# A change to a kernel

A Trainium2 kernel in raw Bass for eight cores. Each change is traced through the code before it is run; then its result is given, and at the end why.

## The inputs

From the reference program:

~~~python
D_MODEL = 1024
BATCH = 16
SEQ = 2048
DEPTH = 1
MEM_LEN = 256
A_HEADS = 8
A_HEAD_DIM = 64
A_WIDTH = A_HEADS * A_HEAD_DIM
MOBA_BLOCK = 256
MOBA_TOPK = 3
Q_BLOCK = 128
G_HEADS = 4
G_WIDTH = D_MODEL - A_WIDTH
G_HEAD_V = G_WIDTH // G_HEADS
G_KEY_WIDTH = G_WIDTH // 2
G_HEAD_K = G_KEY_WIDTH // G_HEADS
G_GATE_RANK = 16
G_GATE_NORM = 16.0
G_CHUNK = 64
MIX_WIDTH = A_WIDTH + G_WIDTH
IN_SPLITS = (A_WIDTH, A_WIDTH, A_WIDTH, G_KEY_WIDTH, G_KEY_WIDTH, G_WIDTH, G_GATE_RANK, G_WIDTH)
IN_COLS = 3 * A_WIDTH + 2 * G_KEY_WIDTH + G_WIDTH + G_GATE_RANK + G_WIDTH
X_HEADS = 4
X_HEAD_DIM = D_MODEL // X_HEADS
D_FF = 4 * D_MODEL
RP_BUCKETS = 32
RP_MAX_DIST = 128
EPS = 1e-6
def setup_inputs(seed: int = 0) -> dict:
    key = jax.random.key(seed)
    ks = jax.random.split(key, 20)
    def nrm(k, shape, scale):
        return jax.random.normal(k, shape, jnp.float32) * scale
    def gain(k, shape):
        return 1.0 + 0.05 * jax.random.normal(k, shape, jnp.float32)
    L = DEPTH
    return {
        "x": nrm(ks[0], (BATCH, SEQ, D_MODEL), 1.0),
        "mem": nrm(ks[1], (BATCH, MEM_LEN, D_MODEL), 1.0),
        "rp_table": nrm(ks[2], (RP_BUCKETS, A_HEADS), 0.5),
        "norm_mix": gain(ks[3], (L, D_MODEL)),
        "w_in": nrm(ks[4], (L, D_MODEL, IN_COLS), D_MODEL ** -0.5),
        "w_gate_up": nrm(ks[5], (L, G_GATE_RANK, G_KEY_WIDTH), G_GATE_RANK ** -0.5),
        "b_gate": nrm(ks[6], (L, G_KEY_WIDTH), 0.1),
        "g_norm": gain(ks[7], (L, G_HEAD_V)),
        "w_out": nrm(ks[8], (L, MIX_WIDTH, D_MODEL), MIX_WIDTH ** -0.5),
        "norm_xattn": gain(ks[9], (L, D_MODEL)),
        "norm_mem": gain(ks[10], (L, D_MODEL)),
        "w_xq": nrm(ks[11], (L, D_MODEL, D_MODEL), D_MODEL ** -0.5),
        "w_xkv": nrm(ks[12], (L, D_MODEL, 2 * D_MODEL), D_MODEL ** -0.5),
        "w_xo": nrm(ks[13], (L, D_MODEL, D_MODEL), D_MODEL ** -0.5),
        "norm_mlp": gain(ks[14], (L, D_MODEL)),
        "w_up": nrm(ks[15], (L, D_MODEL, D_FF), D_MODEL ** -0.5),
        "w_down": nrm(ks[16], (L, D_FF, D_MODEL), D_FF ** -0.5),
        "norm_final": gain(ks[17], (D_MODEL,)),
    }
~~~

## The kernel

This version passes the check below. Parts that the changes do not touch are left out, as marked.

~~~python
import math
from contextlib import ExitStack
from dataclasses import dataclass
import numpy as np
import concourse.bass as bass
import concourse.mybir as mybir
from concourse.bass_utils import run_bass_kernel_spmd
F32 = mybir.dt.float32
BF16 = mybir.dt.bfloat16
AF = mybir.ActivationFunctionType
ALU = mybir.AluOpType
AXL = mybir.AxisListType
D = 1024
MEM = 256
IN_COLS = 3088
DFF = 4096
EPS = 1e-6
NCORES = 8
NT = 16
NG = 4
G = 512
TT = 4
HA, HC = 0, 1
@dataclass
class Job:
# ... lines 26 to 29 left out
    t: int = 0
    c: int = 0
    h: int = 0
    b: int = 0
    free: tuple = ()
    w: int = -1
    keep: bool = False
    src: str = ""
    dst: int = 0
    col: int = 0
    at: int = 0
    xn: int = 0
class Plan:
    def __init__(self):
        self.jobs = []
        self.count = {}
        self.bank_free = {b: () for b in range(8)}
        self.freed_at = {b: b - 8 for b in range(8)}
        self.slabs = []
        self.slab_end = {}
        self.fresh = set()
        self.known = {}
        self.uses = {}
        self.x_loads = 0
        self.x_last = 0
    def n_of(self, kind):
        return self.count.get(kind, 0)
    def add(self, kind, bank=None, frees=None, w=-1, **kw):
        n = self.n_of(kind)
        self.count[kind] = n + 1
        j = Job(kind, n, w=w, **kw)
        if bank is not None:
            j.b = bank
            j.free = self.bank_free[bank]
            assert j.free is not None, (kind, n, bank)
            self.bank_free[bank] = None
            if frees is not None:
                self.release(bank, *[(name, n + 1) for name in frees])
        if w >= 0:
            self.slab_end[w] = (kind + ".pe", n + 1)
            if w in self.fresh:
                self.fresh.discard(w)
                j.keep = True
        self.jobs.append(j)
        return j
    def release(self, bank, *events):
        self.bank_free[bank] = tuple(events)
        self.freed_at[bank] = len(self.jobs)
    def pool(self):
        return min((b for b in range(6) if self.bank_free[b] is not None), key=lambda b: self.freed_at[b])
    def slab(self, name, c0):
        n = len(self.slabs)
        key = (name, c0)
        uses = self.uses.get(key, 0)
        self.uses[key] = uses + 1
        if name == "w_xkv":
            self.slabs.append((key, -1, False))
            return n
        row = self.known.setdefault(key, len(self.known))
        at = row % 2 + (1 if name == "w_in" else 0)
        self.slabs.append((key, row if uses > at else -1, uses == at))
        if uses == at:
            self.fresh.add(n)
        return n
class Filler:
    def __init__(self, att, na, lin, nl, total):
        self.att, self.lin = att, lin
        self.na, self.nl = na, nl
        self.total = total
        self.da = self.dl = 0
        self.sa = self.sl = 0.0
        self.busy = False
    def slot(self, wa, wl):
        self.sa += wa
        self.sl += wl
        if self.total is None:
            return
        while self.dl < self.nl and self.dl < self.nl * self.sl / (0.95 * self.total[1]) - 1e-9:
            self.busy = next(self.lin)
            self.dl += 1
        while self.da < self.na and self.da < self.na * self.sa / (0.98 * self.total[0]) - 1e-9:
            next(self.att)
            self.da += 1
    def settle(self):
        while self.busy:
            self.busy = next(self.lin)
            self.dl += 1
    def end_attention(self):
        for _ in self.att:
            pass
        self.da = self.na
    def end(self):
        self.end_attention()
        for _ in self.lin:
            pass
        self.dl = self.nl
        self.busy = False
        return self.sa, self.sl
def make_plan(nseq):
    first = arrange(nseq, {})
    return arrange(nseq, first.totals)
def arrange(nseq, totals):
    P = Plan()
    P.totals = {}
    ngrp = nseq * NG
    def norm1(src, s, g, t):
        j = P.add("norm1", src=src, s=s, g=g, t=t)
        if src in ("op", "xo"):
            j.at = P.n_of(src)
        elif src != "first":
            P.x_loads += 1
            j.at = 16 * P.x_loads
            j.xn = P.x_last
            P.x_last = j.n + 1
        return j
    def norm2(gain, dst, t):
        P.add("norm2", bank=P.pool(), frees=("norm2.dve",), c=gain, dst=dst, col=t * 128)
    def project_qkv(i, slot):
        s, g = divmod(i, NG)
        a = dict(s=s, g=g)
        hn = P.n_of("norm2")
        w = P.slab("w_in", 0)
        for cb in range(4):
            P.add("qp", bank=P.pool(), frees=("qp.act", "qp.dve"), w=w, c=cb, xn=hn, **a)
            slot(0, 1)
            if cb == 1:
                yield
        w = P.slab("w_in", 512)
        for cb in range(4):
            P.add("kp", bank=P.pool(), frees=("kp.act", "kp.dve"), w=w, c=cb, **a)
            slot(0, 1)
        w = P.slab("w_in", 1024)
        for t in range(4):
            P.add("vp", bank=P.pool(), frees=("vp.act",), w=w, t=t, **a)
            if g >= 2 and t == 1:
                j = P.add("gate", bank=P.pool(), **a)
                P.release(j.b, ("gm.dve", 2 * j.n + 2))
            slot(0, 1)
        yield
        if g >= 2:
            P.add("mt", bank=P.pool(), frees=("mt.act",), **a)
    def project_rest(i, between, slot):
        s, g = divmod(i, NG)
        a = dict(s=s, g=g)
        P.add("lr", bank=P.pool(), frees=("lr.act",), **a)
        w = P.slab("w_in", 1536)
        for cb in range(4):
            P.add("gp", bank=P.pool(), w=w, c=cb, **a)
            P.release(P.jobs[-1].b, ("gp.act" if cb < 2 else "gp.dve", 2 * i + cb % 2 + 1))
            between()
            slot()
        w = P.slab("w_in", 2048)
        for t in range(4):
            P.add("vg", bank=P.pool(), w=w, t=t, **a)
            P.release(P.jobs[-1].b, ("vg.act" if t % 2 == 0 else "vg.dve", 2 * i + t // 2 + 1))
            between()
            slot()
        w = P.slab("w_in", 2576)
        for cb in range(4):
            P.add("rp", bank=P.pool(), frees=("rp.act",), w=w, c=cb, **a)
# ... lines 190 to 195 left out
        def score(idx):
            h, kt = iters[idx]
            i0 = kt - 4 * g
            c = max(0, i0) * 128
            b = P.pool()
            P.add("qk", bank=b, h=h, t=kt, c=c, **a)
            j = P.add("ex", h=h, t=kt, c=c, b=b, col=i0, **a)
            if i0 >= -1:
                P.count["t5"] = P.n_of("t5") + 1
                j.at = P.n_of("t5")
            P.release(b, ("ex.act", j.n + 1))
        def head_out():
            if heads:
                h, last = heads.pop()
                P.add("ho", h=h, b=6 + h % 2, at=last, **a)
                P.release(6 + h % 2, ("ho.dve", P.n_of("ho")))
# ... lines 212 to 227 left out
    def linear(i, norms):
        s, g = divmod(i, NG)
        a = [dict(s=s, g=g, t=t) for t in range(4)]
        def gates(t):
            P.add("ga", bank=P.pool(), frees=("ga.act",), **a[t])
        def sums(t):
            P.add("gb", bank=P.pool(), frees=("gb.act",), **a[t])
# ... lines 235 to 238 left out
        for t in range(4):
# ... lines 240 to 253 left out
            P.add("gr", **a[t])
            P.add("gs", **a[t])
            yield False
            P.add("gn", b=ob, **a[t])
            P.release(ob, ("gn.dve", P.n_of("gn")))
            yield False
            P.add("gf", bank=P.pool(), frees=("gf.dve",), **a[t])
            if norms:
                norm1("x", (i + 1) // NG, (i + 1) % NG, t)
                yield True
                yield True
                norm2(0, HA, t)
            yield False
    def filler(i):
        norms = 0 < i < ngrp - 1
        if i >= ngrp:
            return Filler(iter(()), 0, iter(()), 0, totals.get(i))
        return Filler(attention(i), 8 * (4 * (i % NG) + 4) + 2, linear(i, norms), 2 + 4 * (9 if norms else 7), totals.get(i))
    def memory_kv(s, slot, between):
        hn = P.n_of("norm2")
        for c in range(4):
            w = P.slab("w_xkv", c * 512)
            if c < 2:
                for cb in range(4):
# ... lines 278 to 280 left out
                    slot(0.5, 0.5)
                    between(c * 4 + cb)
            else:
                for mt in range(2):
                    n = P.n_of("vx")
                    P.add("vx", bank=P.pool(), w=w, s=s, t=mt, c=c - 2)
                    P.release(P.jobs[-1].b, ("vx.act" if mt % 2 == 0 else "vx.dve", n // 2 + 1))
                    slot(1, 1)
    def cross(ci, slot, late):
        b = dict(s=ci // NG, g=ci % NG)
        w = P.slab("w_xq", 0)
        def xq(h):
            hn = P.n_of("norm2")
            for c2 in range(2):
                P.add("xq", bank=P.pool(), frees=("xq.act",), w=w, h=h, c=c2, xn=hn if h == 0 else 0, **b)
                slot(1, 1)
        if late:
            early = [P.add("xa", bank=P.pool(), w=w, c=c2, xn=P.n_of("norm2"), **b) for c2 in range(2)]
            norm2(1, HC, 3)
            for j in early:
                P.add("xq", w=w, c=j.c, b=j.b, xn=P.n_of("norm2"), col=384, **b)
                P.release(j.b, ("xq.act", P.n_of("xq")))
        else:
            xq(0)
        slot(0.5, 0)
        for h in range(4):
            for mt in range(2):
                P.add("xs", bank=P.pool(), frees=("xs.act",), h=h, c=mt, **b)
            if h + 1 < 4:
                if h + 1 == 2:
                    w = P.slab("w_xq", 512)
                xq(h + 1)
            else:
                slot(2, 1)
            P.add("xl", bank=P.pool(), frees=("xln.act",), h=h, **b)
            for c2 in range(2):
                P.add("xv", bank=P.pool(), frees=("xv.dve",), h=h, c=c2, **b)
            slot(1, 1)
    def residual(kind, ws, ci, gain):
        b = dict(s=ci // NG, g=ci % NG)
        for t in range(TT):
            for c in range(2):
                P.add(kind, bank=P.pool(), frees=(kind + ".dve",), w=ws[c], t=t, c=c, **b)
                if t == 3:
                    norm2(gain, HC, 1 + c)
                if c:
                    if t == 2:
                        norm2(gain, HC, 0)
                    norm1(kind, b["s"], b["g"], t)
                yield t
    def up(ci, q, slot):
        b = dict(s=ci // NG, g=ci % NG, h=q)
        hn = P.n_of("norm2")
        for c in range(2):
            w = P.slab("w_up", q * 1024 + c * 512)
            early = []
            if q == 0 and c == 0:
                for cb in range(3):
                    early.append(P.add("ua", bank=P.pool(), w=w, c=cb, xn=hn, **b))
                    slot(0, 0)
                norm2(2, HC, 3)
            for cb in range(4):
                if cb < len(early):
                    P.add("up", w=w, c=c * 4 + cb, b=early[cb].b, xn=hn + 1, col=384, **b)
                    P.release(early[cb].b, ("up.act", P.n_of("up")))
                    slot(1, 1)
                else:
                    P.add("up", bank=P.pool(), frees=("up.act",), w=w, c=c * 4 + cb, xn=P.n_of("norm2") if q == 0 and c == 0 else 0, **b)
                    slot(1, 1)
    def down(ci, q, slot):
        b = dict(s=ci // NG, g=ci % NG, h=q)
        for c in range(2):
            w = P.slab("w_down", (q, c))
            for t in range(TT):
                P.add("dn", bank=P.pool(), frees=("dn.dve",), w=w, c=c, t=t, **b)
                slot(1, 1)
                if q == 3 and c == 1 and t:
                    P.add("fin", s=b["s"], g=b["g"], t=t - 1)
    def last_fin(ci):
        P.add("fin", s=ci // NG, g=ci % NG, t=TT - 1)
        if ci + 1 < ngrp - 1:
            P.add("xload", s=(ci + 1) // NG, g=(ci + 1) % NG)
    def nothing(*_):
        pass
# ... lines 365 to 374 left out
    for i in range(ngrp + 1):
        ci = i - 1
# ... lines 377 to 385 left out
                P.totals[0] = f.end()
            for _ in steps:
                pass
        else:
            last_fin(i - 2)
        f = filler(i)
        waits = []
        if ci >= 0:
            ws = (P.slab("w_out", 0), P.slab("w_out", 512))
            for _ in residual("op", ws, ci, 1):
                pass
            waits = [3]
        else:
            for mt in range(2):
                norm2(3, HC, mt)
        def between():
            if waits:
                norm2(1, HC, waits.pop(0))
        if i < ngrp:
            project_rest(i, between, (lambda: f.slot(1, 0)) if ci < 0 else (lambda: f.slot(0.5, 0)))
        if i == ngrp - 1:
            for t in range(3):
                P.add("xpre", t=t, at=P.x_last)
        if ci < 0:
            def next_norm(k):
                if k % 2 == 1:
                    norm2(0, HA, k // 2)
                else:
                    norm1("x", 0, 1, k // 2)
            memory_kv(0, f.slot, next_norm)
            f.end_attention()
            continue
        cross(ci, f.slot, bool(waits))
        f.settle()
        ws = (P.slab("w_xo", 0), P.slab("w_xo", 512))
        for t in residual("xo", ws, ci, 2):
            f.slot(2 if t < 2 else 0, 0)
        kv = i < ngrp and i % NG == 0
        for q in range(4):
            if kv and q == 3:
                f.settle()
                for mt in range(2):
                    norm1("mem", i // NG, 0, mt)
                up(ci, q, lambda wa, wl: f.slot(wa, 0))
                for mt in range(2):
                    norm2(3, HC, mt)
            else:
                up(ci, q, f.slot)
# ... lines 434 to 436 left out
        P.totals[i] = f.end()
# ... lines 438 to 441 left out
def build(nseq=2, T=2048):
    P = make_plan(nseq)
    nc = bass.Bass("TRN2", target_bir_lowering=False)
    def dt(name, shape, dtype=F32, kind="ExternalInput"):
        return nc.dram_tensor(name, shape, dtype, kind=kind).ap()
# ... lines 447 to 465 left out
    def slab_view(name, c0):
        if name == "w_down":
            q, c = c0
            return w_down_d.rearrange("(q k p) n -> p q k n", k=8, p=128)[:, q, :, c * 512:(c + 1) * 512]
        return dram_w[name].rearrange("(k p) c -> p k c", p=128)[:, :, c0:c0 + 512]
    with ExitStack() as st:
        def sb(name, shape, dtype):
            return st.enter_context(nc.sbuf_tensor("sb_" + name, shape, dtype))
        S = {}
        for name in (
                "norm2.pe qp.pe kp.pe vp.pe gp.pe vg.pe lr.pe rp.pe gate.pe mt.pe qk.pe pv.pe ga.pe gb.pe gk.pe gc.pe gd.pe "
                "ge.pe gf.pe kx.pe vx.pe op.pe xq.pe xs.pe xl.pe xv.pe xo.pe up.pe dn.pe "
                "ssq.act lnv.act rstd.act qp.act kp.act vp.act gp.act vg.act lr.act ga.act sp.act rp.act mt.act "
                "ex.act hln.act ho.act gb.act gk.act gd.act gln.act gr.act gs.act kx.act vx.act xq.act xs.act xln.act xl.act "
                "up.act fsq.act fln.act fr.act "
                "const.dve t5c.dve start.dve xn.dve norm2.dve qp.dve kp.dve ks.dve gp.dve vg.dve gm.dve top.dve "
                "gate.dve t5.dve ho.dve gq.dve gc.dve gr.dve gn.dve ge.dve gf.dve kx.dve vx.dve op.dve xv.dve xo.dve up.dve "
                "dn.dve fin.dve "
                "cst blk aug wgl mask t5in gfin xt w0 w1 w2 k0 k1 k2 out0 out1 out2 out3 x1_0 x1_1 x1_2 x1_3").split():
            S[name] = st.enter_context(nc.semaphore(name.replace(".", "_")))
        cst = sb("cst", [128, 448], F32)
        ident_f = cst[:, 0:128]
        triU = cst[:, 128:256]
        causal = cst[:, 256:384]
        pbias = cst[:, 384:448]
        ident_b = sb("ident_b", [128, 128], BF16)
        ones_b = sb("ones_b", [128, 128], BF16)
        KTx = sb("KTx", [128, 8, T], BF16)
        VA = sb("VA", [128, NT, 4, 192], BF16)
# ... lines 495 to 497 left out
        gains = [vecs[:, 8 * i:8 * i + 8] for i in range(4)]
# ... lines 499 to 505 left out
        stat = sb("stat", [128, 48], F32)
        fstat = sb("fstat", [128, 12], F32)
        xt = sb("xt", [128, D], F32)
        xn = sb("xn", [128, 2, D], BF16)
        hAC = sb("hAC", [128, 2, 8, G], BF16)
# ... lines 511 to 515 left out
        QKG = sb("QKG", [128, 4, G], BF16)
        QGT, KGT = QKG[:, 0:2, :], QKG[:, 2:4, :]
# ... lines 518 to 521 left out
        PT = sb("PT", [128, 3, G], BF16)
# ... lines 523 to 543 left out
        vx = sb("vx", [128, 2, D], BF16)
# ... lines 545 to 548 left out
        pb = [st.enter_context(nc.psum_tensor("pbank%d" % i, [128, 512], F32)) for i in range(8)]
        pbh = [pb[i][:, :].bitcast(BF16) for i in range(8)]
        def pe_program(e):
            e.wait_ge(S["cst"], 32)
            e.wait_ge(S["const.dve"], 1)
            for j in P.jobs:
                for name, value in j.free:
                    e.wait_ge(S[name], value)
                bank = pb[j.b]
                wk = wsl[:, j.w % 3]
                gi = j.s * NG + j.g
                tsl = slice(j.t * 128, (j.t + 1) * 128)
                if j.w >= 0:
                    e.wait_ge(S["w%d" % (j.w % 3)], 16 * (j.w // 3 + 1))
                if j.kind == "norm2":
                    e.wait_ge(S["xn.dve"], j.n + 1)
                    for k in range(8):
                        i = e.transpose(pbh[j.b][:, k * 128:(k + 1) * 128], xn[:, j.n % 2, k * 128:(k + 1) * 128], ident_b[:])
                    i.then_inc(S["norm2.pe"], 1)
                elif j.kind in ("qp", "kp", "gp", "rp"):
                    if j.kind == "qp":
                        e.wait_ge(S["norm2.dve"], j.xn)
                    for k in range(8):
                        i = e.matmul(bank[:, :], wk[:, k, j.c * 128:(j.c + 1) * 128], hAC[:, HA, k, :], start=k == 0, stop=k == 7)
                    i.then_inc(S[j.kind + ".pe"], 1)
                elif j.kind in ("vp", "vg"):
                    for k in range(8):
                        i = e.matmul(bank[:, :], hAC[:, HA, k, tsl], wk[:, k, :], start=k == 0, stop=k == 7)
                    i.then_inc(S[j.kind + ".pe"], 1)
                elif j.kind == "lr":
                    if j.n == 0:
                        e.wait_ge(S["wgl"], 16)
                    for k in range(8):
                        i = e.matmul(bank[0:16, :], wglr[:, k, :], hAC[:, HA, k, :], start=k == 0, stop=k == 7)
                    i.then_inc(S["lr.pe"], 1)
                elif j.kind == "gate":
                    e.wait_ge(S["qp.act"], 4 * (gi + 1))
                    e.wait_ge(S["qp.dve"], 4 * (gi + 1))
                    e.wait_ge(S["ks.dve"], j.n + 1)
                    for t in range(4):
# ... lines 589 to 597 left out
                elif j.kind == "qk":
                    if j.h == 0 and j.t == 0:
                        e.wait_ge(S["qp.act"], 4 * (gi + 1))
                        e.wait_ge(S["qp.dve"], 4 * (gi + 1))
                        e.wait_ge(S["kp.act"], 4 * (gi + 1))
                        e.wait_ge(S["kp.dve"], 4 * (gi + 1))
# ... lines 604 to 609 left out
                    e.matmul(bank[:, j.c:512], KTx[0:73, j.h, tsl], QTx[0:73, j.h, j.c:512],
                             start=True, stop=True).then_inc(S["qk.pe"], 1)
                elif j.kind == "pv":
                    if j.h == 0 and j.t == 0:
# ... lines 614 to 619 left out
                elif j.kind == "ga":
# ... lines 621 to 623 left out
                    if j.n == 0:
                        e.wait_ge(S["aug"], 32)
                    e.matmul(bank[:, 0:256], glrT[0:17, tsl], w_aug[0:17, :], start=True, stop=True).then_inc(S["ga.pe"], 1)
                elif j.kind == "gb":
                    e.wait_ge(S["sp.act"], j.n + 1)
# ... lines 629 to 665 left out
                elif j.kind == "kx":
                    if j.c == 0:
                        e.wait_ge(S["norm2.dve"], j.xn)
                    for k in range(8):
                        i = e.matmul(bank[:, 0:256], wk[:, k, (j.c % 4) * 128:(j.c % 4 + 1) * 128], hAC[:, HC, k, 0:256],
                                     start=k == 0, stop=k == 7)
                    i.then_inc(S["kx.pe"], 1)
                elif j.kind == "vx":
                    for k in range(8):
                        i = e.matmul(bank[:, :], hAC[:, HC, k, tsl], wk[:, k, :], start=k == 0, stop=k == 7)
                    i.then_inc(S["vx.pe"], 1)
                elif j.kind == "op":
                    for k in range(8):
                        if j.t == 0 and j.c == 0:
                            if k < 4:
                                e.wait_ge(S["ho.dve"], gi * 8 + 2 * k + 2)
                            elif k == 4:
                                e.wait_ge(S["gf.dve"], (gi + 1) * 4)
                        i = e.matmul(bank[:, :], mixT[:, k, tsl], wk[:, k, :], start=k == 0, stop=k == 7)
                    i.then_inc(S["op.pe"], 1)
                elif j.kind in ("xa", "xq"):
                    if j.xn:
                        e.wait_ge(S["norm2.dve"], j.xn)
                    cb = (j.h % 2) * 2 + j.c
                    c0, c1 = (0, 384) if j.kind == "xa" else (j.col, 512)
                    for k in range(8):
                        i = e.matmul(bank[:, c0:c1], wk[:, k, cb * 128:(cb + 1) * 128], hAC[:, HC, k, c0:c1],
                                     start=k == 0, stop=k == 7)
                    if j.kind == "xq":
                        i.then_inc(S["xq.pe"], 1)
                elif j.kind == "xs":
                    e.wait_ge(S["xq.act"], 2 * (j.n // 2 + 1))
                    if j.h == 0 and j.g == 0:
                        e.wait_ge(S["kx.act"], 4 * (j.s + 1))
# ... lines 700 to 709 left out
                elif j.kind == "xv":
                    if j.h == 0 and j.g == 0:
                        e.wait_ge(S["vx.act"], 2 * (j.s + 1))
                        e.wait_ge(S["vx.dve"], 2 * (j.s + 1))
                    c0 = (2 * j.h + j.c) * 128
                    for mt in range(2):
                        i = e.matmul(bank[:, :], vx[:, mt, c0:c0 + 128], PTx[:, mt, :], start=mt == 0, stop=mt == 1)
                    i.then_inc(S["xv.pe"], 1)
                elif j.kind == "xo":
                    for k in range(8):
                        if j.t == 0 and j.c == 0:
                            e.wait_ge(S["xv.dve"], 8 * gi + k + 1)
                        i = e.matmul(bank[:, :], big[:, k, tsl], wk[:, k, :], start=k == 0, stop=k == 7)
                    i.then_inc(S["xo.pe"], 1)
                elif j.kind in ("ua", "up"):
                    if j.xn:
                        e.wait_ge(S["norm2.dve"], j.xn)
                    cb = j.c % 4
                    c0, c1 = (0, 384) if j.kind == "ua" else (j.col, 512)
# ... lines 729 to 731 left out
                    if j.kind == "up":
                        i.then_inc(S["up.pe"], 1)
                elif j.kind == "dn":
                    for k in range(8):
                        if j.t == 0 and j.c == 0:
                            e.wait_ge(S["up.dve"], j.n // 8 * 8 + k + 1)
                        i = e.matmul(bank[:, :], big[:, k, tsl], wk[:, k, :], start=k == 0, stop=k == 7)
                    i.then_inc(S["dn.pe"], 1)
        def act_program(e):
            for j in P.jobs:
                bank = pb[j.b]
                gi = j.s * NG + j.g
                if j.kind == "norm1":
                    sl = 3 * (j.n % 16)
                    ssq, lnv, rs = stat[:, sl:sl + 1], stat[:, sl + 1:sl + 2], stat[:, sl + 2:sl + 3]
                    if j.src in ("op", "xo"):
                        e.wait_ge(S[j.src + ".dve"], j.at)
                        src = x1[:, j.t, :]
                    elif j.src == "first":
                        e.wait_ge(S["x1_%d" % j.t], 16)
                        src = x1[:, j.t, :]
                    else:
                        e.wait_ge(S["xt"], j.at)
                        src = xt[:, :]
                    if j.n >= 2:
                        e.wait_ge(S["norm2.pe"], j.n - 1)
                    e.activation(xn[:, j.n % 2, :], src, AF.Square, accum_out=ssq).then_inc(S["ssq.act"], 1)
                    e.wait_ge(S["ssq.act"], j.n + 1)
                    e.activation(lnv, ssq, AF.Ln, bias=EPS, scale=1.0 / D).then_inc(S["lnv.act"], 1)
                    e.wait_ge(S["lnv.act"], j.n + 1)
                    e.activation(rs, lnv, AF.Exp, scale=-0.5).then_inc(S["rstd.act"], 1)
                elif j.kind == "qp":
                    if j.n == 0:
                        e.wait_ge(S["start.dve"], 1)
                    e.wait_ge(S["qp.pe"], j.n + 1)
                    e.activation(QTx[0:64, 2 * j.c, :], bank[0:64, :], AF.Copy, scale=0.125).then_inc(S["qp.act"], 1)
                elif j.kind == "kp":
                    e.wait_ge(S["kp.pe"], j.n + 1)
# ... lines 770 to 787 left out
                elif j.kind == "rp":
                    e.wait_ge(S["rp.pe"], j.n + 1)
                    e.activation(mixT[:, 4 + j.c, :], bank[:, :], AF.Silu).then_inc(S["rp.act"], 1)
                elif j.kind == "mt":
                    e.wait_ge(S["mt.pe"], j.n + 1)
                    if j.n:
                        e.wait_ge(S["mask"], 128 * j.n)
                    e.copy(mk[:, :], pbh[j.b][0:64, 0:512]).then_inc(S["mt.act"], 1)
                elif j.kind == "ex":
                    if j.at:
                        e.wait_ge(S["t5.dve"], j.at)
                    else:
                        e.wait_ge(S["qk.pe"], j.n + 1)
                    e.activation(PT[:, j.n % 3, j.c:512], bank[:, j.c:512], AF.Exp).then_inc(S["ex.act"], 1)
                elif j.kind == "ho":
                    lo, oo = (64, 0) if j.h % 2 == 0 else (0, 64)
                    e.wait_ge(S["pv.pe"], j.at)
                    if j.n:
                        e.wait_ge(S["ho.dve"], j.n)
# ... lines 807 to 821 left out
                elif j.kind == "gk":
                    e.wait_ge(S["gk.pe"], j.n + 1)
                    e.copy(khat[:, :], pbh[j.b][:, 0:256]).then_inc(S["gk.act"], 1)
                elif j.kind == "gd":
                    e.wait_ge(S["gd.pe"], j.n + 1)
                    e.activation(o_r[:, :, :].rearrange("p a b -> p (a b)"), bank[:, :], AF.Square).then_inc(S["gd.act"], 1)
                elif j.kind == "gr":
                    gs = gstat[:, j.n % 2, :]
# ... lines 830 to 839 left out
                elif j.kind == "vx" and j.t == 0:
                    e.wait_ge(S["vx.pe"], j.n + 1)
                    e.copy(vx[:, j.t, j.c * 512:(j.c + 1) * 512], bank[:, :]).then_inc(S["vx.act"], 1)
                elif j.kind == "xq":
                    e.wait_ge(S["xq.pe"], j.n + 1)
                    e.activation(qxT[:, j.c, :], bank[:, :], AF.Copy, scale=1.0 / 16).then_inc(S["xq.act"], 1)
                elif j.kind == "xs":
                    e.wait_ge(S["xs.pe"], j.n + 1)
# ... lines 848 to 855 left out
                elif j.kind == "up":
                    e.wait_ge(S["up.pe"], j.n + 1)
                    if j.n >= 2:
                        e.wait_ge(S["up.dve"], j.n - 1)
                    e.activation(rtmp[:, j.n % 2, :], bank[:, :], AF.Relu).then_inc(S["up.act"], 1)
                elif j.kind == "fin":
                    sl = 3 * j.t
                    ssq, lnv, rs = fstat[:, sl:sl + 1], fstat[:, sl + 1:sl + 2], fstat[:, sl + 2:sl + 3]
                    e.wait_ge(S["dn.dve"], 32 * gi + 29 + j.t)
                    e.activation(rtmp[:, :, :].rearrange("p a b -> p (a b)"), x1[:, j.t, :], AF.Square,
                                 accum_out=ssq).then_inc(S["fsq.act"], 1)
                    e.wait_ge(S["fsq.act"], j.n + 1)
                    e.activation(lnv, ssq, AF.Ln, bias=EPS, scale=1.0 / D).then_inc(S["fln.act"], 1)
                    e.wait_ge(S["fln.act"], j.n + 1)
                    e.activation(rs, lnv, AF.Exp, scale=-0.5).then_inc(S["fr.act"], 1)
        def dve_program(e):
            e.memset(ones_b[:], 1.0)
            e.wait_ge(S["cst"], 32)
            e.tensor_copy(ident_b[:], ident_f).then_inc(S["const.dve"], 1)
            for j in P.jobs:
                bank = pb[j.b]
# ... lines 877 to 890 left out
                        e.memset(QTx[64:72, :, :], 1.0)
                    e.memset(S_f[:, :, :], 0.0)
                    e.memset(S_b[:, :, :], 0.0)
                    e.memset(ksum_f[:, :, :], 0.0).then_inc(S["start.dve"], 1)
                    e.wait_ge(S["start.dve"], j.s + 1)
                elif j.kind == "norm1":
                    src = xt[:, :] if j.src in ("x", "mem") else x1[:, j.t, :]
                    sl = 3 * (j.n % 16)
                    e.wait_ge(S["rstd.act"], j.n + 1)
                    e.tensor_scalar(xn[:, j.n % 2, :], src, stat[:, sl + 2:sl + 3], None, ALU.mult).then_inc(S["xn.dve"], 1)
                elif j.kind == "norm2":
                    e.wait_ge(S["norm2.pe"], j.n + 1)
                    e.tensor_tensor(hAC[:, j.dst, :, j.col:j.col + 128], pbh[j.b].rearrange("p (a b) -> p a b", b=128),
                                    gains[j.c].unsqueeze(2).to_broadcast([128, 8, 128]), ALU.mult).then_inc(S["norm2.dve"], 1)
                elif j.kind == "qp":
                    e.wait_ge(S["qp.pe"], j.n + 1)
                    e.tensor_scalar(QTx[0:64, 2 * j.c + 1, :], bank[64:128, :], 0.125, None, ALU.mult).then_inc(S["qp.dve"], 1)
                elif j.kind == "kp":
                    e.wait_ge(S["kp.pe"], j.n + 1)
                    e.tensor_copy(KTx[0:64, 2 * j.c + 1, j.g * G:(j.g + 1) * G], bank[64:128, :])
                    e.wait_ge(S["kp.act"], j.n + 1)
                    e.tensor_reduce(ksum_f[:, j.c, 2 * j.g:2 * j.g + 2], bank[:, :].rearrange("p (a b) -> p a b", b=256),
                                    AXL.X, ALU.add).then_inc(S["kp.dve"], 1)
                    if j.c == 3 and j.g >= 2:
                        e.wait_ge(S["kp.dve"], j.n + 1)
                        e.tensor_scalar(ksum_x[:, :, 0, :], ksum_f[0:64, :, :], 1.0 / 256, None, ALU.mult)
                        e.tensor_scalar(ksum_x[:, :, 1, :], ksum_f[64:128, :, :], 1.0 / 256, None,
                                        ALU.mult).then_inc(S["ks.dve"], 1)
                elif j.kind == "gp" and j.c >= 2:
                    e.wait_ge(S["gp.pe"], j.n + 1)
# ... lines 921 to 924 left out
                elif j.kind == "gate":
                    e.wait_ge(S["gate.pe"], j.n + 1)
                    for half in range(2):
                        B = 2 * j.g + half
# ... lines 929 to 958 left out
                elif j.kind == "ho":
                    oo = 0 if j.h % 2 == 0 else 64
                    e.wait_ge(S["ho.act"], j.n + 1)
                    e.tensor_tensor(mixT[oo:oo + 64, j.h // 2, :], bank[oo:oo + 64, :], rl[oo:oo + 64, :],
                                    ALU.mult).then_inc(S["ho.dve"], 1)
                elif j.kind == "gq":
                    e.wait_ge(S["gb.act"], j.n + 1)
# ... lines 966 to 976 left out
                elif j.kind == "gc":
                    e.wait_ge(S["gc.pe"], j.n + 1)
                    e.tensor_tensor(ATm[:, :, :], bank[:, :].rearrange("p (a b) -> p a b", b=128),
                                    causal.unsqueeze(1).to_broadcast([128, 4, 128]), ALU.mult).then_inc(S["gc.dve"], 1)
                elif j.kind == "gr":
                    e.wait_ge(S["gd.act"], j.n + 1)
                    e.tensor_reduce(gstat[:, j.n % 2, 0:4], o_r[:, :, :], AXL.X, ALU.add).then_inc(S["gr.dve"], 1)
                elif j.kind == "gn":
                    e.wait_ge(S["gr.act"], j.n + 1)
                    e.tensor_tensor(o_r[:, :, :], bank[:, :].rearrange("p (a b) -> p a b", b=128),
                                    gstat[:, j.n % 2, 8:12].unsqueeze(2).to_broadcast([128, 4, 128]),
                                    ALU.mult).then_inc(S["gn.dve"], 1)
                elif j.kind == "ge":
                    e.wait_ge(S["ge.pe"], j.n + 1)
# ... lines 991 to 997 left out
                elif j.kind == "gf":
                    e.wait_ge(S["gf.pe"], j.n + 1)
                    if j.t == 0:
                        e.wait_ge(S["rp.act"], 4 * (gi + 1))
                    mx = mixT[:, 4:8, tsl]
                    e.scalar_tensor_tensor(mx, bank[:, :].rearrange("p (a b) -> p a b", b=128), gnorm, mx, ALU.mult,
                                           ALU.mult).then_inc(S["gf.dve"], 1)
                elif j.kind == "kx" and j.n % 2:
                    e.wait_ge(S["kx.pe"], j.n + 1)
                    e.tensor_copy(kxT[:, j.c, :], bank[:, 0:256]).then_inc(S["kx.dve"], 1)
                elif j.kind == "vx" and j.t == 1:
                    e.wait_ge(S["vx.pe"], j.n + 1)
                    e.tensor_copy(vx[:, j.t, j.c * 512:(j.c + 1) * 512], bank[:, :]).then_inc(S["vx.dve"], 1)
                elif j.kind in ("op", "xo", "dn"):
                    if j.kind == "op" and j.c == 0:
# ... lines 1013 to 1015 left out
                    if j.kind == "dn" and j.h == 0 and j.t == 0 and j.c == 0:
                        e.wait_ge(S["xo.dve"], 8 * (gi + 1))
                    if j.kind == "dn" and j.h:
                        e.wait_ge(S["dn.dve"], j.n - 7)
                    e.wait_ge(S[j.kind + ".pe"], j.n + 1)
                    xs = x1[:, j.t, j.c * 512:(j.c + 1) * 512]
# ... lines 1022 to 1026 left out
                elif j.kind == "xv":
                    e.wait_ge(S["xl.act"], j.n // 2 + 1)
                    e.wait_ge(S["xv.pe"], j.n + 1)
                    e.tensor_tensor(big[:, 2 * j.h + j.c, :], bank[:, :], rlx[:, :], ALU.mult).then_inc(S["xv.dve"], 1)
                elif j.kind == "up":
                    e.wait_ge(S["up.act"], j.n + 1)
                    r = rtmp[:, j.n % 2, :]
                    e.tensor_tensor(big[:, j.c, :], r, r, ALU.mult).then_inc(S["up.dve"], 1)
                elif j.kind == "fin":
                    sl = 3 * j.t
# ... lines 1037 to 1039 left out
                    e.scalar_tensor_tensor(x1[:, j.t, :], x1[:, j.t, :], fstat[:, sl + 2:sl + 3], gfin[:, :], ALU.mult,
                                           ALU.mult).then_inc(S["fin.dve"], 1)
        def sp_program(e):
            e.dma_start(out=cst[:], in_=cst_d).then_inc(S["cst"], 16)
            e.dma_start(out=vecs[:], in_=vecs_d).then_inc(S["cst"], 16)
            for j in P.jobs:
                gi = j.s * NG + j.g
                if j.kind == "norm1" and j.src in ("x", "mem"):
                    if j.xn:
                        e.wait_ge(S["xn.dve"], j.xn)
                    t0 = j.t * 128 + (j.g * G if j.src == "x" else 0)
                    src = (x_d if j.src == "x" else mem_d)[j.s, t0:t0 + 128, :]
                    e.dma_start(out=xt[:, :], in_=src).then_inc(S["xt"], 16)
                elif j.kind == "xload":
                    for t in range(TT):
# ... lines 1055 to 1062 left out
                elif j.kind == "xpre":
                    if j.t < 2:
                        e.wait_ge(S["rp.pe"], 4 * NG * nseq)
                    elif j.t == 2:
                        e.wait_ge(S["xn.dve"], j.at)
                    else:
                        e.wait_ge(S["gq.dve"], 4 * NG * nseq)
                    t0 = T - G + j.t * 128
                    e.dma_start(out=x_last[j.t], in_=x_d[nseq - 1, t0:t0 + 128, :]).then_inc(S["x1_%d" % j.t], 16)
                elif j.kind == "fin":
                    e.wait_ge(S["fin.dve"], j.n + 1)
                    t0 = j.g * G + j.t * 128
                    e.dma_start(out=out_d[j.s, t0:t0 + 128, :], in_=x1[:, j.t, :]).then_inc(S["out%d" % j.t], 16)
                elif j.kind == "mt":
                    e.wait_ge(S["mt.act"], j.n + 1)
                    for h in range(8):
                        e.dma_start(out=QTx[64:72, h, :], in_=mk[h * 8:(h + 1) * 8, :]).then_inc(S["mask"], 16)
                elif j.keep:
                    key = P.slabs[j.w][0]
                    e.wait_ge(S["w%d" % (j.w % 3)], 16 * (j.w // 3 + 1))
                    e.dma_start(out=wcopy_d[P.known[key]], in_=wsl[:, j.w % 3]).then_inc(S["k%d" % (j.w % 3)], 16)
            for t in range(TT):
                e.wait_ge(S["out%d" % t], 16 * NG * nseq)
        def pool_program(e):
            kept = [0, 0, 0]
            for i, ((name, c0), row, first) in enumerate(P.slabs):
# ... lines 1089 to 1094 left out
                if i >= 3:
                    end, value = P.slab_end[i - 3]
                    e.wait_ge(S[end], value)
                    if P.slabs[i - 3][2]:
                        kept[i % 3] += 16
# ... lines 1100 to 1107 left out
                def _(e):
                    pe_program(e)
                @block.scalar
                def _(e):
                    act_program(e)
                @block.vector
                def _(e):
                    dve_program(e)
                @block.gpsimd
                def _(e):
                    pool_program(e)
                @block.sync
                def _(e):
                    sp_program(e)
    return nc
def _rel_bucket_np(d):
    d = np.maximum(d, 0)
    large = 16 + (np.log(np.maximum(d, 1).astype(np.float32) / np.float32(16)) / np.float32(math.log(128 / 16))
                  * np.float32(16)).astype(np.int32)
    large = np.minimum(large, 31)
    return np.where(d < 16, d, large)
# ... lines 1129 to 1154 left out
    rp = np.asarray(rp_table, np.float32)
# ... lines 1156 to 1165 left out
_NC_CACHE = {}
# ... lines 1167 to 1170 left out
    Bt, T, _ = x.shape
# ... lines 1172 to 1194 left out
~~~

## The check

Each version is built for the chip and then run in the instruction-level simulator with its race detector on. The run must end, and the outputs must be finite and agree with the reference within bounds. A version can fail by a data race, a semaphore race, a deadlock, NaN or inf, wrong values, a read of memory that it has not written, or a refusal by the build. The simulator fills memory that was never written with NaN and refuses most reads of bytes that still belong to an earlier tile. The race detector takes semaphore waits and drains, with what follows from them, as order. Queue order serves between TensorE's matmuls and transposes, except in the row-tile case below; on another engine it does not order a compute instruction's write after an earlier compute instruction's read, whatever the distance. It also counts as data races, when nothing orders them, two engines on one PSUM bank and 32-partition quadrant, reads included; two matmuls from different row tiles of one tiling mode into one bank and quadrant; and two Pool instructions in which different Q7 cores both read or both write the same 16 partitions, the cores being counted from each operand's start partition. A wait on an engine's compute instruction covers its earlier compute instructions. Most reads of SBUF or PSUM bytes last written under another tensor's name are refused, padding included.

## Change 1, to the kernel above

~~~diff
--- before.py
+++ after.py
@@ -39,6 +39,9 @@
     col: int = 0
     at: int = 0
     xn: int = 0
+    xg: int = 0
+    slot: int = 0
+    hold: tuple = ()
 class Plan:
     def __init__(self):
         self.jobs = []
@@ -52,6 +55,8 @@
         self.uses = {}
         self.x_loads = 0
         self.x_last = 0
+        self.xn_used = [(), ()]
+        self.norms = 0
     def n_of(self, kind):
         return self.count.get(kind, 0)
     def add(self, kind, bank=None, frees=None, w=-1, **kw):
@@ -133,7 +138,8 @@
     P.totals = {}
     ngrp = nseq * NG
     def norm1(src, s, g, t):
-        j = P.add("norm1", src=src, s=s, g=g, t=t)
+        n = P.n_of("norm1")
+        j = P.add("norm1", src=src, s=s, g=g, t=t, slot=n % 2, hold=P.xn_used[n % 2])
         if src in ("op", "xo"):
             j.at = P.n_of(src)
         elif src != "first":
@@ -143,14 +149,22 @@
             P.x_last = j.n + 1
         return j
     def norm2(gain, dst, t):
-        P.add("norm2", bank=P.pool(), frees=("norm2.dve",), c=gain, dst=dst, col=t * 128)
+        P.norms += 1
+        j = P.add("norm2", bank=P.pool(), frees=("norm2.dve",), c=gain, dst=dst, col=t * 128, slot=(P.norms - 1) % 2, at=P.norms)
+        P.xn_used[j.slot] = (("norm2.pe", j.n + 1),)
+    def normd(dst, t, *readers):
+        P.norms += 1
+        j = P.add("normd", dst=dst, col=t * 128, slot=(P.norms - 1) % 2, at=P.norms, hold=readers)
+        P.xn_used[j.slot] = (("nd", 16 * (j.n + 1)),)
+    def normg(gain, dst, t):
+        P.add("normg", c=gain, dst=dst, col=t * 128)
     def project_qkv(i, slot):
         s, g = divmod(i, NG)
         a = dict(s=s, g=g)
         hn = P.n_of("norm2")
         w = P.slab("w_in", 0)
         for cb in range(4):
-            P.add("qp", bank=P.pool(), frees=("qp.act", "qp.dve"), w=w, c=cb, xn=hn, **a)
+            P.add("qp", bank=P.pool(), frees=("qp.act", "qp.dve"), w=w, c=cb, xn=hn, xg=P.n_of("normg"), **a)
             slot(0, 1)
             if cb == 1:
                 yield
@@ -260,9 +274,10 @@
             P.add("gf", bank=P.pool(), frees=("gf.dve",), **a[t])
             if norms:
                 norm1("x", (i + 1) // NG, (i + 1) % NG, t)
+                normd(HA, t, ("rp.pe", 4 * (i + 1)))
                 yield True
                 yield True
-                norm2(0, HA, t)
+                normg(0, HA, t)
             yield False
     def filler(i):
         norms = 0 < i < ngrp - 1
@@ -290,9 +305,9 @@
         b = dict(s=ci // NG, g=ci % NG)
         w = P.slab("w_xq", 0)
         def xq(h):
-            hn = P.n_of("norm2")
+            hg = P.n_of("normg")
             for c2 in range(2):
-                P.add("xq", bank=P.pool(), frees=("xq.act",), w=w, h=h, c=c2, xn=hn if h == 0 else 0, **b)
+                P.add("xq", bank=P.pool(), frees=("xq.act",), w=w, h=h, c=c2, xg=hg if h == 0 else 0, **b)
                 slot(1, 1)
         if late:
             early = [P.add("xa", bank=P.pool(), w=w, c=c2, xn=P.n_of("norm2"), **b) for c2 in range(2)]
@@ -316,17 +331,19 @@
             for c2 in range(2):
                 P.add("xv", bank=P.pool(), frees=("xv.dve",), h=h, c=c2, **b)
             slot(1, 1)
-    def residual(kind, ws, ci, gain):
+    def residual(kind, ws, ci, gain, by_dma):
         b = dict(s=ci // NG, g=ci % NG)
         for t in range(TT):
             for c in range(2):
                 P.add(kind, bank=P.pool(), frees=(kind + ".dve",), w=ws[c], t=t, c=c, **b)
-                if t == 3:
+                if t == 3 and not by_dma:
                     norm2(gain, HC, 1 + c)
                 if c:
-                    if t == 2:
+                    if t == 2 and not by_dma:
                         norm2(gain, HC, 0)
                     norm1(kind, b["s"], b["g"], t)
+                    if by_dma:
+                        normd(HC, t, ("up.pe", P.n_of("up")), ("vx.pe", P.n_of("vx")))
                 yield t
     def up(ci, q, slot):
         b = dict(s=ci // NG, g=ci % NG, h=q)
@@ -392,15 +409,16 @@
         waits = []
         if ci >= 0:
             ws = (P.slab("w_out", 0), P.slab("w_out", 512))
-            for _ in residual("op", ws, ci, 1):
+            for _ in residual("op", ws, ci, 1, i < ngrp):
                 pass
-            waits = [3]
+            waits = [3] if i == ngrp else [None, 0, 1, None, 2, None, 3]
         else:
             for mt in range(2):
                 norm2(3, HC, mt)
         def between():
-            if waits:
-                norm2(1, HC, waits.pop(0))
+            t = waits.pop(0) if waits else None
+            if t is not None:
+                normg(1, HC, t)
         if i < ngrp:
             project_rest(i, between, (lambda: f.slot(1, 0)) if ci < 0 else (lambda: f.slot(0.5, 0)))
         if i == ngrp - 1:
@@ -418,7 +436,7 @@
         cross(ci, f.slot, bool(waits))
         f.settle()
         ws = (P.slab("w_xo", 0), P.slab("w_xo", 512))
-        for t in residual("xo", ws, ci, 2):
+        for t in residual("xo", ws, ci, 2, False):
             f.slot(2 if t < 2 else 0, 0)
         kv = i < ngrp and i % NG == 0
         for q in range(4):
@@ -480,7 +498,7 @@
                 "up.act fsq.act fln.act fr.act "
                 "const.dve t5c.dve start.dve xn.dve norm2.dve qp.dve kp.dve ks.dve gp.dve vg.dve gm.dve top.dve "
                 "gate.dve t5.dve ho.dve gq.dve gc.dve gr.dve gn.dve ge.dve gf.dve kx.dve vx.dve op.dve xv.dve xo.dve up.dve "
-                "dn.dve fin.dve "
+                "dn.dve fin.dve normg.dve nd "
                 "cst blk aug wgl mask t5in gfin xt w0 w1 w2 k0 k1 k2 out0 out1 out2 out3 x1_0 x1_1 x1_2 x1_3").split():
             S[name] = st.enter_context(nc.semaphore(name.replace(".", "_")))
         cst = sb("cst", [128, 448], F32)
@@ -561,13 +579,15 @@
                 if j.w >= 0:
                     e.wait_ge(S["w%d" % (j.w % 3)], 16 * (j.w // 3 + 1))
                 if j.kind == "norm2":
-                    e.wait_ge(S["xn.dve"], j.n + 1)
+                    e.wait_ge(S["xn.dve"], j.at)
                     for k in range(8):
-                        i = e.transpose(pbh[j.b][:, k * 128:(k + 1) * 128], xn[:, j.n % 2, k * 128:(k + 1) * 128], ident_b[:])
+                        i = e.transpose(pbh[j.b][:, k * 128:(k + 1) * 128], xn[:, j.slot, k * 128:(k + 1) * 128], ident_b[:])
                     i.then_inc(S["norm2.pe"], 1)
                 elif j.kind in ("qp", "kp", "gp", "rp"):
                     if j.kind == "qp":
                         e.wait_ge(S["norm2.dve"], j.xn)
+                        if j.xg:
+                            e.wait_ge(S["normg.dve"], j.xg)
                     for k in range(8):
                         i = e.matmul(bank[:, :], wk[:, k, j.c * 128:(j.c + 1) * 128], hAC[:, HA, k, :], start=k == 0, stop=k == 7)
                     i.then_inc(S[j.kind + ".pe"], 1)
@@ -686,6 +706,8 @@
                 elif j.kind in ("xa", "xq"):
                     if j.xn:
                         e.wait_ge(S["norm2.dve"], j.xn)
+                    if j.xg:
+                        e.wait_ge(S["normg.dve"], j.xg)
                     cb = (j.h % 2) * 2 + j.c
                     c0, c1 = (0, 384) if j.kind == "xa" else (j.col, 512)
                     for k in range(8):
@@ -753,9 +775,9 @@
                     else:
                         e.wait_ge(S["xt"], j.at)
                         src = xt[:, :]
-                    if j.n >= 2:
-                        e.wait_ge(S["norm2.pe"], j.n - 1)
-                    e.activation(xn[:, j.n % 2, :], src, AF.Square, accum_out=ssq).then_inc(S["ssq.act"], 1)
+                    for name, value in j.hold:
+                        e.wait_ge(S[name], value)
+                    e.activation(xn[:, j.slot, :], src, AF.Square, accum_out=ssq).then_inc(S["ssq.act"], 1)
                     e.wait_ge(S["ssq.act"], j.n + 1)
                     e.activation(lnv, ssq, AF.Ln, bias=EPS, scale=1.0 / D).then_inc(S["lnv.act"], 1)
                     e.wait_ge(S["lnv.act"], j.n + 1)
@@ -897,11 +919,15 @@
                     src = xt[:, :] if j.src in ("x", "mem") else x1[:, j.t, :]
                     sl = 3 * (j.n % 16)
                     e.wait_ge(S["rstd.act"], j.n + 1)
-                    e.tensor_scalar(xn[:, j.n % 2, :], src, stat[:, sl + 2:sl + 3], None, ALU.mult).then_inc(S["xn.dve"], 1)
+                    e.tensor_scalar(xn[:, j.slot, :], src, stat[:, sl + 2:sl + 3], None, ALU.mult).then_inc(S["xn.dve"], 1)
                 elif j.kind == "norm2":
                     e.wait_ge(S["norm2.pe"], j.n + 1)
                     e.tensor_tensor(hAC[:, j.dst, :, j.col:j.col + 128], pbh[j.b].rearrange("p (a b) -> p a b", b=128),
                                     gains[j.c].unsqueeze(2).to_broadcast([128, 8, 128]), ALU.mult).then_inc(S["norm2.dve"], 1)
+                elif j.kind == "normg":
+                    e.wait_ge(S["nd"], 16 * (j.n + 1))
+                    ht = hAC[:, j.dst, :, j.col:j.col + 128]
+                    e.tensor_tensor(ht, ht, gains[j.c].unsqueeze(2).to_broadcast([128, 8, 128]), ALU.mult).then_inc(S["normg.dve"], 1)
                 elif j.kind == "qp":
                     e.wait_ge(S["qp.pe"], j.n + 1)
                     e.tensor_scalar(QTx[0:64, 2 * j.c + 1, :], bank[64:128, :], 0.125, None, ALU.mult).then_inc(S["qp.dve"], 1)
@@ -1073,6 +1099,11 @@
                     e.wait_ge(S["fin.dve"], j.n + 1)
                     t0 = j.g * G + j.t * 128
                     e.dma_start(out=out_d[j.s, t0:t0 + 128, :], in_=x1[:, j.t, :]).then_inc(S["out%d" % j.t], 16)
+                elif j.kind == "normd":
+                    e.wait_ge(S["xn.dve"], j.at)
+                    for name, value in j.hold:
+                        e.wait_ge(S[name], value)
+                    e.dma_start(out=hAC[:, j.dst, :, j.col:j.col + 128], in_=xn[:, j.slot, :], transpose=True).then_inc(S["nd"], 16)
                 elif j.kind == "mt":
                     e.wait_ge(S["mt.act"], j.n + 1)
                     for h in range(8):
~~~

### Trace

1. Hunks in order.
- `Job` gains `xg`, `slot`, `hold`; `Plan` gains `xn_used` and `norms`.
- `norm1` records `slot=n % 2` and `hold=P.xn_used[n % 2]`.
- `norm2` takes its slot and `at` from `P.norms`; it records `norm2.pe` as the event freeing the slot.
- New `normd` (SP DMA transpose, xn to hAC, semaphore `nd`) and `normg` (DVE gain in place, semaphore `normg.dve`).
- `qp` gains `xg`; in `linear`, `norm2(0, HA, t)` becomes `normd` then `normg`.
- `xq` waits on `xg`; `residual` gains `by_dma`, used for `op` when `i < ngrp`.
- `waits` becomes `[None, 0, 1, None, 2, None, 3]`, with `[3]` kept for the tail.
- PE, ACT, DVE and SP programs follow these fields. No buffer or bank is added.

2. Does `P.norms` match norm1's numbering? Each consumer takes slot `(P.norms - 1) % 2` and `at=P.norms`, so consumer m must follow norm1 m in order. In `linear`, `norm1` is followed at once by `normd`. In `residual("xo", ..., False)`, norm1 t0 and t1 are added, then norm2 for column 0 precedes norm1 t2, and columns 1 and 2 follow. Column 3 comes in `up`. Could a filler normd get between? `f.settle()` runs before it, and the slots there are `f.slot(2 if t < 2 else 0, 0)` and `slot(0, 0)`, which leave `sl` unchanged. The memory norms use `f.slot(wa, 0)` after a settle. Order holds, and every `hold` is set by the consumer two norms earlier.

3. Are the gains applied in the same order as the transposes? In one `op` residual, normd for t 0..3 is added. `project_rest` calls `between()` four times in gp and four times in vg, eight calls for seven list entries, so normg 0, 1, 2, 3 all come out. The filler's `wl` is 0 there, so no HA normd enters between. HA normd t and normg t are paired inside `linear`, with `f.settle()` or `f.end()` finishing the pair. The n-th normg therefore names the n-th normd. With `waits` empty, `late` is False and xq waits `xg`. In the tail, `waits = [3]` and `norm2(1, HC, 3)` still serve the late branch.

4. Old readers of hAC. HC was read by xa, xq, ua, up, kx and vx. `normd(HC, t, ("up.pe", P.n_of("up")), ("vx.pe", P.n_of("vx")))` waits for the last up and vx; the Trainium skill states that matmuls complete in program order, so earlier kx, xq and ua are covered. HA was read by qp, kp, vp, lr, gp, vg and last rp; `("rp.pe", 4 * (i + 1))` covers group i. Previous DVE writes were waited for by those readers. No unordered overwrite is found here.

5. Does anything block for ever? SP walks `P.jobs` in order. A normd waits for xn.dve of the norm1 just before it, and for PE counts of jobs already in the plan. ACT's hold names an earlier normd or norm2. The keep copies and fin stores ahead of it on SP also wait for earlier jobs. All new waits point backwards in the plan, so no cycle appears in the printed lines. Part of the pool program is left out.

6. Is the DMA legal? `out=hAC[:, j.dst, :, j.col:j.col + 128]` is [128, 8, 128], `in_=xn[:, j.slot, :]` is [128, 1024], both bf16. It is issued from SP, the destination is SBUF, there are 128 partitions, and column starts move by 256 bytes. These meet the stated limits (HWDGE, 2-byte type, multiple of 16 partitions). Element (p, k, c) is meant to be xn[c, 128k+p], the layout the PE transposes gave. Whether the builder takes this three-dimensional form with `transpose=True` is not stated; it remains a small risk. All transposes are on SP, so only one transposing stream exists.

7. The in-place normg reads and writes bf16 of hAC with the fp32 gain broadcast as second input. All three operands start at partition 0. It rounds to bf16 once more than before, which is a minor error. The consumers wait `normg.dve`: qp through `xg=P.n_of("normg")`, xq through `hg` for h == 0, and later heads follow on the same queue.

8. Now the semaphore itself. Each normd does `.then_inc(S["nd"], 16)`, with a single `nd` for both xn slots. Waits are ACT's hold `("nd", 16 * (j.n + 1))` and DVE's `e.wait_ge(S["nd"], 16 * (j.n + 1))`. Take the first by-DMA residual, i = 1, ci = 0, and call its transposes 0..3:
- norm1 t0 has a hold on an earlier norm2; DVE writes xn; SP issues DMA 0, `nd` 0 to 16.
- norm1 t1 uses the other slot, whose hold is also an earlier `norm2.pe`. Nothing in its chain (op.dve, Square, Ln, Exp, xn.dve) waits on `nd`.
- SP then waits xn.dve for t1, plus up.pe and vx.pe, and issues DMA 1. SP has no wait for DMA 0. Both can be in flight, and `nd` climbs towards 32.
- norm1 t2 waits `nd >= 16` before Square overwrites xn slot of DMA 0.

9. Can that wait be met without DMA 0? The Trainium skill says a DMA runs on up to sixteen engines finishing independently, and that two DMAs in flight sharing a semaphore let the wait for the first pass on the second's early completions. It also says that completion is not FIFO per issuing engine. So for example 12 increments of DMA 0 and 4 of DMA 1 reach 16 while DMA 0 is still reading xn. The queue being SP for both does not order them. This follows directly from the code: the value 16 can be met by different increments.

10. Does a later instruction restore the order? DMA 2 is issued after xn.dve for t2, which is after ACT's `nd >= 16`; DMA 1 and DMA 2 then overlap likewise, with norm1 t3 waiting `nd >= 32`. normg 0's wait for 16 suffers the same way, as DMA 1 need not wait for it. In the middle, HA normd t and t+1 are usually separated by normg t on DVE, so the residual is the clear case. The surrounding code keeps the overlapping streams that it waits for one DMA at a time on separate semaphores: `w0 w1 w2`, `k0 k1 k2`, `out0` to `out3`, `x1_0` to `x1_3`. `xt` is shared, but each load waits `xn.dve` of the previous use, so only one is in flight.

11. Weighing. Numbering, gain order, hAC readers and the SP order close. The fault is the shared `nd`: at transposes 0 and 1 of the first `op` residual by DMA, the wait for 16 is not tied to one transpose. The overwriting of xn would be a data-race consequence of it, but the semaphore ambiguity is met first. A refusal of the transpose form is the smaller risk, and so is a detector that takes same-queue increments as ordered. The forecast is a semaphore race.

Verdict before the run: it fails with a semaphore race (chance of passing: 21 in 100).

### Result

The version failed with a semaphore race.

~~~text
SemaphoreRace: Activation (I-15577) waits for semaphore $191 nd >= 16, which can be met by SP (I-24494) (incremented it to 16) and also by SP (I-24498) (incremented it to 32): on hardware the wait may pass after either.
~~~

## Trying a fix

Steps 8 to 10 found this fault. I-15577 is an Activation wait for `nd >= 16` taken from `j.hold`; I-24494 and I-24498 are SP transposes of `normd` bringing the shared `nd` to 16 and 32, with nothing ordering the second after the wait. Each xn slot needs its own semaphore and count.

~~~diff
--- before.py
+++ after.py
@@ -58,4 +58,6 @@
         self.xn_used = [(), ()]
         self.norms = 0
+        self.nd_count = [0, 0]
+        self.nd_events = []
     def n_of(self, kind):
         return self.count.get(kind, 0)
@@ -156,7 +158,10 @@
         P.norms += 1
         j = P.add("normd", dst=dst, col=t * 128, slot=(P.norms - 1) % 2, at=P.norms, hold=readers)
-        P.xn_used[j.slot] = (("nd", 16 * (j.n + 1)),)
+        P.nd_count[j.slot] += 1
+        event = ("nd%d" % j.slot, 16 * P.nd_count[j.slot])
+        P.nd_events.append(event)
+        P.xn_used[j.slot] = (event,)
     def normg(gain, dst, t):
-        P.add("normg", c=gain, dst=dst, col=t * 128)
+        P.add("normg", c=gain, dst=dst, col=t * 128, hold=(P.nd_events[P.n_of("normg")],))
     def project_qkv(i, slot):
         s, g = divmod(i, NG)
@@ -499,5 +504,5 @@
                 "const.dve t5c.dve start.dve xn.dve norm2.dve qp.dve kp.dve ks.dve gp.dve vg.dve gm.dve top.dve "
                 "gate.dve t5.dve ho.dve gq.dve gc.dve gr.dve gn.dve ge.dve gf.dve kx.dve vx.dve op.dve xv.dve xo.dve up.dve "
-                "dn.dve fin.dve normg.dve nd "
+                "dn.dve fin.dve normg.dve nd0 nd1 "
                 "cst blk aug wgl mask t5in gfin xt w0 w1 w2 k0 k1 k2 out0 out1 out2 out3 x1_0 x1_1 x1_2 x1_3").split():
             S[name] = st.enter_context(nc.semaphore(name.replace(".", "_")))
@@ -926,5 +931,6 @@
                                     gains[j.c].unsqueeze(2).to_broadcast([128, 8, 128]), ALU.mult).then_inc(S["norm2.dve"], 1)
                 elif j.kind == "normg":
-                    e.wait_ge(S["nd"], 16 * (j.n + 1))
+                    for name, value in j.hold:
+                        e.wait_ge(S[name], value)
                     ht = hAC[:, j.dst, :, j.col:j.col + 128]
                     e.tensor_tensor(ht, ht, gains[j.c].unsqueeze(2).to_broadcast([128, 8, 128]), ALU.mult).then_inc(S["normg.dve"], 1)
@@ -1104,5 +1110,5 @@
                     for name, value in j.hold:
                         e.wait_ge(S[name], value)
-                    e.dma_start(out=hAC[:, j.dst, :, j.col:j.col + 128], in_=xn[:, j.slot, :], transpose=True).then_inc(S["nd"], 16)
+                    e.dma_start(out=hAC[:, j.dst, :, j.col:j.col + 128], in_=xn[:, j.slot, :], transpose=True).then_inc(S["nd%d" % j.slot], 16)
                 elif j.kind == "mt":
                     e.wait_ge(S["mt.act"], j.n + 1)
~~~

The next transpose of a slot is issued after `xn.dve` of a norm whose Square followed Activation's wait for that slot's previous transpose. Its increment is therefore ordered after that wait and after the counts that `normg` awaits on DVE. One semaphore is added, and no wait points forward in the plan. The chief remaining risk is a fault hidden so far, such as the transpose's three-dimensional layout giving wrong values or a reader behind a left-out line; passing is more likely than not. Chance of passing: 77 in 100.

The patched version passed the check.

The run confirms that one semaphore and one count for each xn slot remove the race, and that the patched version ends with outputs in bounds; it was not run on a chip. The patch cures the fault: `hold` and `normg` now wait for the count of the very transpose they need. It adds one semaphore but no wait, and transposes of different slots may still overlap. A semaphore for each slot is not the only remedy, as the try's word "needs" suggests: holding back each transpose until the one before it has completed would also order the counts, but would give up that overlap. The transposes and the gain in place remain, so no part of the change is given up.

## Why change 1 failed

The rule is in the Trainium skill's DMA page: up to 16 engines finish independently, so two DMAs in flight on one semaphore can fill a wait meant for the first. Before the change, ACT waited on `norm2.pe`, which the last of the eight in-order PE transposes of each `norm2` raised by 1, so a count named one `norm2`.

By that page a chip could be harmed: the early wait could let Square overwrite xn under a running transpose, or `normg` read unfinished hAC. Not run.

The trace in hindsight. Steps 8 to 10 decided it, and they hold.

Step 7 is false where it says that the change "rounds to bf16 once more than before": `xn` was already bf16, the PE transpose wrote it uncast into the bf16 view `pbh`, and the gain multiply rounded once into `hAC`; now the DMA moves the same bf16 values and `normg` rounds once. The verdict did not rest on this.

The patched version keeps the same `dma_start(..., transpose=True)` shape, so step 6's doubt about the builder is settled, and step 5's doubt about a cycle, which rested partly on the left-out pool program, is settled for that version's run. Step 11's doubt, a detector taking same-queue increments as ordered, is refuted by the first run.

To carry over. When several DMAs increment one semaphore and some engine waits for a value below the final total, check that each increment the wait does not count is ordered after that wait or after the increments it counts; issuing both DMAs from one queue gives neither order.
